# A change to a kernel

A Trainium2 kernel in raw Bass. Each change is traced through the code before it is run; then its result is given, and at the end why.

## The inputs

From the reference program:

~~~python
D_MODEL = 1024
BATCH = 1
SEQ = 512
DEPTH = 1
HEAD_DIM = 64
A_Q_HEADS = 6
A_KV_HEADS = 2
A_GROUPS = A_Q_HEADS // A_KV_HEADS
B_Q_HEADS = 6
B_KV_HEADS = 2
B_GROUPS = B_Q_HEADS // B_KV_HEADS
M_HEADS = 4
N_MEM = 256
GRID_W = 64
Q_BLOCK = 128
WINDOW = 128
ROPE_THETA = 10000.0
N_BRANCHES = 3
N_EXPERTS = 32
TOP_K = 4
D_EXPERT = D_MODEL
SWIGLU_ALPHA = 1.702
SWIGLU_LIMIT = 7.0
MOE_BLOCK = 128
EPS = 1e-6
A_Q = A_Q_HEADS * HEAD_DIM
A_KV = A_KV_HEADS * HEAD_DIM
B_Q = B_Q_HEADS * HEAD_DIM
B_KV = B_KV_HEADS * HEAD_DIM
M_Q = M_HEADS * HEAD_DIM
GATE_W = N_BRANCHES * D_MODEL
IN_WIDTH = A_Q + 2 * A_KV + B_Q + 2 * B_KV + M_Q + GATE_W
kernel_name = "hybrid_gated_gqa_window_memory_moe_encoder"
_drawn_inputs = setup_inputs
def setup_inputs(seed: int = 0) -> dict:
    key = jax.random.key(seed)
    ks = jax.random.split(key, 24)
    f32 = jnp.float32
    w = lambda k, shape, fan_in: jax.random.normal(k, shape, f32) * fan_in ** -0.5
    gain = lambda k, shape: 1.0 + 0.02 * jax.random.normal(k, shape, f32)
    small = lambda k, shape, sc: sc * jax.random.normal(k, shape, f32)
    L = DEPTH
    return {
        "x": jax.random.normal(ks[0], (BATCH, SEQ, D_MODEL), f32),
        "mem": jax.random.normal(ks[1], (BATCH, N_MEM, D_MODEL), f32),
        "norm_mix": gain(ks[2], (L, D_MODEL)),
        "w_in": w(ks[3], (L, D_MODEL, IN_WIDTH), D_MODEL),
        "q_norm_a": gain(ks[4], (L, HEAD_DIM)),
        "k_norm_a": gain(ks[5], (L, HEAD_DIM)),
        "sink_b": small(ks[6], (L, B_Q_HEADS), 0.5),
        "norm_mem": gain(ks[7], (L, D_MODEL)),
        "w_mem_kv": w(ks[8], (L, D_MODEL, 2 * M_Q), D_MODEL),
        "w_branch_a": w(ks[9], (L, A_Q, D_MODEL), A_Q),
        "w_branch_b": w(ks[10], (L, B_Q, D_MODEL), B_Q),
        "w_branch_m": w(ks[11], (L, M_Q, D_MODEL), M_Q),
        "w_out": w(ks[12], (L, D_MODEL, D_MODEL), D_MODEL),
        "norm_ffn": gain(ks[13], (L, D_MODEL)),
        "w_router": w(ks[14], (L, D_MODEL, N_EXPERTS), D_MODEL),
        "b_router": small(ks[15], (L, N_EXPERTS), 0.01),
        "w_gate_up": w(ks[16], (L, N_EXPERTS, D_MODEL, 2 * D_EXPERT), D_MODEL),
        "b_gate_up": small(ks[17], (L, N_EXPERTS, 2 * D_EXPERT), 0.02),
        "w_down": w(ks[18], (L, N_EXPERTS, D_EXPERT, D_MODEL), D_EXPERT),
        "b_down": small(ks[19], (L, N_EXPERTS, D_MODEL), 0.02),
        "norm_final": gain(ks[20], (D_MODEL,)),
    }
def setup_inputs(seed=0):
    import zlib
    import numpy as np
    out = dict(_drawn_inputs(seed))
    spreads = {}
    factors = {'norm_mix': 3.018,
     'q_norm_a': 6.422,
     'k_norm_a': 7.023,
     'sink_b': 61.576,
     'norm_mem': 5.471,
     'b_gate_up': 18.361,
     'b_down': 21.312,
     'norm_final': 8.678,
     'norm_ffn': 4.428,
     'b_router': 6.634}
    for name, (base, spread) in spreads.items():
        noise = np.random.default_rng([zlib.crc32(name.encode()), seed]).standard_normal(out[name].shape)
        drawn = base * np.exp(spread * noise) if base else spread * noise
        out[name] = __import__('jax').numpy.asarray(drawn.astype(out[name].dtype))
    for name, factor in factors.items():
        out[name] = (out[name] * factor).astype(out[name].dtype)
    return out
~~~

## The kernel

This version passes the check below. Parts that the changes do not touch are left out, as marked.

~~~python
from contextlib import ExitStack
import numpy as np
import concourse.bass as bass
from concourse import mybir
ALU = mybir.AluOpType
ACT = mybir.ActivationFunctionType
AX_X = mybir.AxisListType.X
F32 = mybir.dt.float32
F32R = mybir.dt.float32r
BF16 = mybir.dt.bfloat16
I32 = mybir.dt.int32
U32 = mybir.dt.uint32
P = 128
D = 1024
SEQ = 512
TB = SEQ // P
KD = D // P
N_MEM = 256
MB = N_MEM // P
HD = 64
N_Q = 6
GROUPS = 3
M_HEADS = 4
GRID_W = 64
EPS = 1e-6
SCALE = HD ** -0.5
MASKED = -1e30
N_EXP = 32
TOP_K = 4
ALPHA = 1.702
LIMIT = 7.0
SLOTS = 96
MAX_JOBS = (SEQ * TOP_K + N_EXP * (SLOTS - 1)) // SLOTS + 1
MOST_BLOCKS = -(-SEQ // SLOTS)
MIN_PAIRS = SEQ * TOP_K // SLOTS // 2
NJ = MAX_JOBS + MAX_JOBS % 2 + 1
CHOICES = TB * TOP_K
LIMIT_SIG = LIMIT * ALPHA
QA, KA, VA = 0, 384, 512
QB, KB, VB = 640, 1024, 1152
QM, GATES = 1280, 1536
COLS = 512
UNIT = KD * COLS
W_ROPE = 4 * TB * HD
def constants():
    pos = np.arange(SEQ, dtype=np.int32)
    def cos_sin(p, d):
        inv = np.float32(10000.0) ** (-np.arange(0, d, 2, dtype=np.float32) / np.float32(d))
        ang = p.astype(np.float32)[:, None] * inv[None, :].astype(np.float32)
        c, s = np.cos(ang), np.sin(ang)
        return np.concatenate([c, c], 1), np.concatenate([-s, s], 1)
    row_c, row_s = cos_sin(pos // GRID_W, HD // 2)
    col_c, col_s = cos_sin(pos % GRID_W, HD // 2)
# ... lines 54 to 63 left out
    before = (p[:, None] < p[None, :]).astype(np.float32)
# ... lines 65 to 67 left out
    fixed = np.concatenate([np.eye(P), counter, cols, before, mask_prev, mask_next], 1)
    return np.ascontiguousarray(fixed.astype(np.float32)), np.ascontiguousarray(rope.astype(np.float32))
class Tally:
    def __init__(self, eng, sem, start=0):
        self.eng, self.sem, self.n = eng, sem, start
    def inc(self, ins):
        ins.then_inc(self.sem, 1)
        self.n += 1
    def link(self, ins):
        self.inc(ins)
        self.eng.wait_ge(self.sem, self.n)
def encoder_kernel(nc, x, mem, norm_mix, w_in, q_norm_a, k_norm_a, sink_b, norm_mem, w_mem_kv,
                   w_branch_a, w_branch_b, w_branch_m, w_out, norm_ffn, w_router, b_router,
                   w_gate_up, b_gate_up, w_down, b_down, norm_final, fixed, rope, out):
    ctx = ExitStack()
    with ctx:
        KIB = 1024
        base = -(-nc.sbuf_base // 32) * 32
        ctx.enter_context(nc.sbuf_tensor("whole_sbuf", [P, (nc.sbuf_usable_end - base - 64) // 4], F32))
        def sb(name, shape, dt, at):
            return nc.alloc_sbuf_tensor_at(name, shape, dt, offset=base + at)
        def sem(name):
            return ctx.enter_context(nc.semaphore(name))
# ... lines 91 to 126 left out
        def small(name, shape, dt):
            nonlocal at
            t = sb(name, shape, dt, at)
            size = int(np.prod(shape[1:])) * (2 if dt == BF16 else 4)
            at += -(-size // 32) * 32
            return t
        band = small("band", [P, 3, P], BF16)
        bias_mark = sb("bias_mark", [1, 1], F32, 206 * KIB + 1824)
# ... lines 135 to 164 left out
        before = small("before", [P, P], F32)
# ... lines 166 to 197 left out
        A_AT = (96, 104, 64, 72, 80, 88, 32, 40, 48, 56, 144, 152)
        a_w = [sb(f"a_w{i}", [P, 2 * D], F32, at * KIB) for i, at in enumerate(A_AT)]
        l_w = [sb(f"l_w{i}", [P, 2 * D], F32R, at * KIB) for i, at in enumerate(A_AT)]
        h_w = [sb(f"h_w{i}", [P, 2 * D], F32R, at * KIB) for i, at in enumerate((0, 8, 16, 24, 128, 136, 112, 120))]
# ... lines 202 to 237 left out
        LAST_BANK = (0, 2, 6, 4)
        ps = ctx.enter_context(nc.psum_tensor("ps", [P, 8, 512], F32))
        h2_rows = nc.dram_tensor("h2_rows", (SEQ + SLOTS, D), F32).ap()
        x_rows = nc.dram_tensor("x_rows", (SEQ + SLOTS, D), F32).ap()
# ... lines 242 to 253 left out
        first_in = sem("first_in")
        part_in = [sem(f"part_in{i}") for i in range(12)]
        x2_in = sem("x2_in")
        router_in = sem("router_in")
# ... lines 258 to 364 left out
        def kview(t, k, n):
            return t[:, 0:k * n].rearrange("p (k n) -> p k n", k=k)
        def unit_parts(u):
            r = kview(raw[u % 2], KD, COLS)
            if u < 3:
                return [(r, w_in_k[:, :, u * COLS:(u + 1) * COLS])]
            if u == 3:
                return [(r, w_kv_k)]
            if u >= 16:
                return [(r, w_out_k[:, :, (u - 16) * COLS:(u - 15) * COLS])]
            half, branch = (u - 4) // 2 // 3, (u - 4) // 2 % 3
            if u % 2 == 0:
                c = GATES + branch * D + half * COLS
                return [(r, w_in_k[:, :, c:c + COLS])]
            n = slice(half * COLS, (half + 1) * COLS)
            if branch == 2:
                return [(r[:, 0:2, :], w_branch_m[0].rearrange("(k p) n -> p k n", p=P)[:, :, n])]
            w = (w_branch_a, w_branch_b)[branch][0].rearrange("(g j d) n -> g d j n", g=2, d=HD)
            return [(r[HD * g:HD * (g + 1), 0:GROUPS, :], w[g][:, :, n]) for g in range(2)]
        UNITS = 18
        BANK = [6 if u == 3 else 4 * (u % 2) for u in range(18)]
        UNIT_K = [KD] * 4 + [KD, 3, KD, 3, KD, 2] * 2 + [KD, KD]
        UNIT_TB = [TB, TB, TB, MB] + [TB] * 14
        GEMMS = [0]
# ... lines 389 to 394 left out
        def halves(u):
            mid = (UNIT_K[u] + 1) // 2
            return ((0, mid), (mid, UNIT_K[u]))
        def split_high(act, u, parts=(0, 1)):
            if u >= 2:
                act.wait_ge(gemm_ps, GEMMS[u - 1])
            for n in parts:
                a, b = halves(u)[n]
                act.wait_ge(*((first_in, 16) if u == a == 0 else (raw_in[u % 2], RAW_BASE[u])))
                nc.scalar.activation(wh[u % 2][:, a * COLS:b * COLS], raw[u % 2][:, a * COLS:b * COLS],
                                     ACT.Copy).then_inc(wh_done, 1)
        def split_low(dve, u, parts=(0, 1)):
            for n in parts:
                a, b = halves(u)[n]
                dve.wait_ge(wh_done, 2 * u + n + 1)
                nc.vector.tensor_tensor(wl[u % 2][:, a * COLS:b * COLS], raw[u % 2][:, a * COLS:b * COLS],
                                        wh[u % 2][:, a * COLS:b * COLS].bitcast(F32), ALU.subtract).then_inc(wl_done, 1)
        TWO_HEADS = [("a", j, j) for j in range(GROUPS)]
        TWO_HEADS += [("m", GROUPS + j, 2 * GROUPS + j) for j in range(M_HEADS // 2)]
        TWO_HEADS += [("b", j, GROUPS + j) for j in range(GROUPS)]
        NP = len(TWO_HEADS)
        STEPS = NP * TB
        FIRST_B = TB * (GROUPS + M_HEADS // 2)
        WIDTH = {"m": N_MEM, "a": SEQ, "b": 3 * P}
        ITEMS = [("k", KA, None), ("q", QA, 0), ("q", QA + P, 1), ("q", QA + 2 * P, 2),
                 ("q", QM, 3), ("m", None, 5), ("q", QM + P, 4),
                 ("q", QB, 0), ("k", KB, None), ("q", QB + P, 1), ("q", QB + 2 * P, 2)]
        ITEM_AT = {2: 4, 3: 5, 6: 6, 10: 7, 11: 8, 14: 9, 18: 10}
        ITEMS_OF = [2, 3, 4, 6, 7, 9, 10, 11]
        ITEM_STEP = {n: s for s, n in ITEM_AT.items()}
        def window(qb):
            lo, hi = max(qb - 1, 0), min(qb + 2, TB)
            return lo, hi, lo - (qb - 1)
        wgu = w_gate_up[0].rearrange("e (k p) n -> e p k n", p=P)
        wdn = w_down[0].rearrange("e (k p) n -> e p k n", p=P)
        DN_PARTS = KD // 2
        PARTS, A_SLOTS, H_SLOTS = KD + DN_PARTS, 12, 8
        H_LEAD, LOW_LEAD = 8, 7
        W1, G1 = 2 * UNITS, GEMMS[UNITS]
        def value(i, per_pair, plus):
            return i * (2 * per_pair) + plus
        def stream(b, p):
            return KD + b * PARTS + p
        def wait_raw(eng, i, m):
            eng.wait_ge(part_in[m % A_SLOTS], i * 32 + 16 * (m // A_SLOTS + 1))
        def wait_high(eng, i, m):
            eng.wait_ge(wh_done, i * (2 * PARTS) + (W1 + m + 1))
        def wait_low(eng, i, m):
            eng.wait_ge(wl_done, i * (2 * PARTS) + (W1 + m + 1))
        def wait_part(eng, i, m):
            eng.wait_ge(gemm_ps, i * (2 * PARTS) + (G1 + m + 1))
        block = ctx.enter_context(nc.Block())
        @block.sync
        def _(sp):
            sp.dma_start(ident[:], fixed[:, 0:P]).then_inc(ident_in, 16)
            def load_unit(u):
                if u >= 2:
                    sp.wait_ge(wl_done, 2 * (u - 1))
                for dst, src in unit_parts(u):
                    sp.dma_start(dst, src).then_inc(raw_in[u % 2], 16)
            mid = KD // 2
            sp.dma_start(kview(raw[0], KD, COLS)[:, 0:mid, :], w_in_k[:, 0:mid, 0:COLS]).then_inc(first_in, 16)
            for t in range(TB):
                sp.dma_start(x_sb[:, t, 0:COLS], x[0, t * P:(t + 1) * P, 0:COLS]).then_inc(x_left_in[t], 16)
            for t in range(TB):
                sp.dma_start(x_sb[:, t, COLS:], x[0, t * P:(t + 1) * P, COLS:]).then_inc(x_right_in[t], 16)
            sp.dma_start(kview(raw[0], KD, COLS)[:, mid:, :], w_in_k[:, mid:, 0:COLS]).then_inc(raw_in[0], 16)
            load_unit(1)
            for t in range(MB):
                sp.dma_start(mem_sb[:, t, :], mem[0, t * P:(t + 1) * P, :]).then_inc(mem_in, 16)
            sp.dma_start(rope_sb[:].rearrange("p a t d -> p (a t d)"), rope[:, 0:W_ROPE // 2]).then_inc(rope_in, 16)
            for h in range(8):
                gain = q_norm_a if h < N_Q else k_norm_a
                sp.dma_start(head_gain[:, h, :], gain.to_broadcast([P, HD])).then_inc(rope_in, 16)
            sp.dma_start(sinks[:], sink_b.to_broadcast([P, N_Q])).then_inc(rope_in, 16)
            for u in range(2, UNITS):
                load_unit(u)
                if u == 5:
                    sp.wait_ge(gemm_ps, GEMMS[4])
                    sp.dma_start(rope_b[:].rearrange("p a t d -> p (a t d)"), rope[:, W_ROPE // 2:]).then_inc(rope_b_in, 16)
            sp.wait_ge(y_ps, STEPS)
            sp.dma_start(ffn_gain[:], norm_ffn.to_broadcast([P, D])).then_inc(router_in, 16)
            sp.wait_ge(gemm_ps, GEMMS[16])
            sp.dma_start(router_w[:], w_router[0].rearrange("(k p) e -> p k e", p=P)).then_inc(router_in, 16)
            sp.dma_start(router_b[:], b_router.to_broadcast([P, N_EXP])).then_inc(router_in, 16)
            sp.dma_start(before[:], fixed[:, 2 * P + 8:3 * P + 8]).then_inc(router_in, 16)
            sp.wait_ge(gated_done, 6 * TB)
            sp.wait_ge(merge_done, 4 * TB)
            sp.wait_ge(bias_ready, 1)
            for t in range(TB):
                sp.dma_start(x2[:, t, :], x[0, t * P:(t + 1) * P, :]).then_inc(x2_in, 16)
            def load_gu(e, m, k):
                sp.dma_start(a_w[m % A_SLOTS][:], wgu[e, :, k, :]).then_inc(part_in[m % A_SLOTS], 16)
            def load_dn(e, m, q):
                sp.dma_start(a_w[m % A_SLOTS][:].rearrange("p (k n) -> p k n", k=2), wdn[e, :, 2 * q:2 * q + 2, :]).then_inc(part_in[m % A_SLOTS], 16)
            for k in (0, 1):
                load_gu(0, k, k)
            for n in range(2):
                sp.wait_ge(wl_done, 2 * (UNITS - 1 + n))
                for k in (2 + 2 * n, 3 + 2 * n):
                    load_gu(0, k, k)
            sp.dma_start(h2_rows[SEQ:SEQ + SLOTS, :], x[0, 0:SLOTS, :]).then_inc(rows_out, 16)
            sp.wait_ge(gemm_ps, GEMMS[UNITS - 1])
            for k in (6, 7):
                load_gu(0, k, k)
            for t in range(TB):
                sp.wait_ge(x2_done, TB + t + 1)
                sp.dma_start(x_rows[t * P:(t + 1) * P, :], x2[:, t, :]).then_inc(rows_out, 16)
                sp.wait_ge(h2_done, t + 1)
                sp.dma_start(h2_rows[t * P:(t + 1) * P, :], h2[:, t, :]).then_inc(rows_out, 16)
            sp.wait_ge(gemm_ps, G1)
            sp.wait_ge(table_ready, 1)
            sp.wait_ge(xg_in[0], 16)
            pairs_but_one = sp.value_load(job_table[0:1, 1, 1:2], min_val=MIN_PAIRS - 1, max_val=NJ // 2 - 1)
            with sp.Fori(0, pairs_but_one) as i:
                for b in range(2):
                    e_gu = sp.value_load(job_table[0:1, 0, bass.ds(i * 2 + b + 1, 1)], min_val=0, max_val=N_EXP - 1)
                    e_dn = sp.value_load(job_table[0:1, 0, bass.ds(i * 2 + b, 1)], min_val=0, max_val=N_EXP - 1)
                    for k in range(KD):
                        wait_part(sp, i, stream(b, k) - A_SLOTS)
                        load_gu(e_gu, stream(b, k), k)
                    for q in range(DN_PARTS):
                        wait_part(sp, i, stream(b, KD + q) - A_SLOTS)
                        load_dn(e_dn, stream(b, KD + q), q)
            e_last = [sp.value_load(job_table[0:1, 0, bass.ds(pairs_but_one * 2 + b, 1)], min_val=0, max_val=N_EXP - 1) for b in range(2)]
            for p in range(PARTS + DN_PARTS):
                m = stream(0, p)
                wait_part(sp, pairs_but_one, m - A_SLOTS)
                if p < KD:
                    load_gu(e_last[1], m, p)
                else:
                    load_dn(e_last[(p - KD) // DN_PARTS], m, (p - KD) % DN_PARTS)
            wait_part(sp, pairs_but_one, stream(0, KD - 1))
            sp.dma_start(final_gain[:], norm_final.rearrange("(a n) -> a n", a=1).to_broadcast([P, D])).then_inc(fgain_in, 16)
            for t in range(TB):
# ... lines 530 to 541 left out
        def _(act):
# ... lines 543 to 564 left out
            def take_mem():
                for q in range(KD // 2):
                    act.wait_ge(tr_ps, KD + q + 1)
                    for k in (2 * q, 2 * q + 1):
                        ins = nc.scalar.activation(mem_hi[:, k, :], ps[:, 4 + q, (k % 2) * N_MEM:(k % 2 + 1) * N_MEM], ACT.Identity,
                                                   scale=gains[:, KD + k:KD + k + 1])
                    ins.then_inc(h_hi_done, 1)
            def take_proj(u, pieces, row=0):
                for t in range(UNIT_TB[u]):
                    if u == 0 and t == 2:
                        take_mem()
                    act.wait_ge(gemm_ps, GEMMS[u] + t + 1)
                    for dst, a, b in pieces(t):
                        src, n = ps[:, BANK[u] + t, a:b], b - a
                        if n == N_Q * HD:
                            dst = dst.rearrange("p (j g d) -> p g j d", g=2, d=HD)
                            src = src.rearrange("p (g j d) -> p g j d", g=2, d=HD)
                        ins = nc.scalar.activation(dst, src, ACT.Copy, scale=row_rstd[:, row + t:row + t + 1])
                    ins.then_inc(proj_done, 1)
# ... lines 584 to 591 left out
            def take_item(n):
                kind, _, slot = ITEMS[n]
                bank = 4 + n % 2 if n < 4 else 6 + (ITEM_STEP[n] // TB + 1) % 2
                act.wait_ge(qk_ps, n + 1)
                nc.scalar.activation(k_t[:] if kind == "k" else q_t[:, slot, :], ps[:, bank, :], ACT.Copy).then_inc(qk_done, 1)
            def exps(s):
                kind = TWO_HEADS[s // TB][0]
                w = WIDTH[kind]
                act.wait_ge(max_ready, s + 1)
                if s >= 2:
                    act.wait_ge(pt_ps, 2 * (s - 1))
                for g in range(2):
                    nc.scalar.activation(probs[:, 2 * (s % 2) + g, 0:w], ps[:, 2 * (s % 2) + g, 0:w], ACT.Exp, bias=neg_max[:, s % 2, g:g + 1],
                                         scale=SCALE, accum_out=row_sum[:, s % 2, g:g + 1]).then_inc(exp_done, 1)
                if kind == "b":
                    act.wait_ge(arg_ready, s - FIRST_B + 1)
                    nc.scalar.activation(sink_exp[:, s % 2, :], sink_arg[:, s % 2, :], ACT.Exp).then_inc(sink_done, 1)
            def take_probs_t(s):
                kind, qb = TWO_HEADS[s // TB][0], s % TB
                lo, hi = window(qb)[:2] if kind == "b" else (0, WIDTH[kind] // P)
                if s >= 2:
                    act.wait_ge(y_ps, s - 1)
                for g in range(2):
                    act.wait_ge(pt_ps, 2 * s + g + 1)
                    nc.scalar.activation(probs_t[:, s % 2, g, lo:hi, :], ps[:, 4 + g, 0:(hi - lo) * P].rearrange("p (c q) -> p c q", q=P),
                                         ACT.Copy).then_inc(pt_done, 1)
            def take_y(n):
                act.wait_ge(y_ps, TB * (n + 1))
                nc.scalar.activation(y_t[:, TWO_HEADS[n][2], :], ps[:, 6 + n % 2, :], ACT.Copy).then_inc(y_done, 1)
# ... lines 621 to 639 left out
            def take_merged(ks):
                for k in ks:
                    act.wait_ge(mt_ps, k + 1)
                    nc.scalar.activation(h_hi[:, k, :], ps[:, k, :], ACT.Copy).then_inc(m_hi_done, 1)
            for i in range(6):
                g = 4 + 2 * i
                for t in range(TB):
                    act.wait_ge(gemm_ps, GEMMS[g] + t + 1)
                    if i:
                        act.wait_ge(gated_done, TB * (i - 1) + t + 1)
                    nc.scalar.activation(gate_sb[:, t, :], ps[:, t, :], ACT.Sigmoid, scale=row_rstd[:, t:t + 1]).then_inc(gate_done, 1)
                if i == 5:
                    take_merged(range(KD // 2))
                split_high(act, g + 2)
                split_high(act, g + 3)
            take_merged(range(KD // 2, KD))
            def square(t):
                act.wait_ge(x2_done, TB + t + 1)
                if t:
                    act.wait_ge(sq2_done, t)
                nc.scalar.activation(ps[:, 2:4, :], x2[:, t, :].rearrange("p (a n) -> p a n", a=2), ACT.Square,
                                     accum_out=row_ss[:, t:t + 1]).then_inc(sq2_done, 1)
            def root(t):
                act.wait_ge(ms2_ready, t + 1)
                nc.scalar.activation(row_rt[:, t:t + 1], row_ms[:, t:t + 1], ACT.Sqrt).then_inc(rt2_ready, 1)
            def take_x2(t):
                act.wait_ge(x2t_ps, t + 1)
                if t:
                    act.wait_ge(lg_ps, t)
                nc.scalar.activation(x2_t[:, 4:8, :], ps[:, 1, :].rearrange("p (k m) -> p k m", k=4),
                                     ACT.Copy).then_inc(x2t_a, 1)
            def moe_high(i, m):
                wait_raw(act, i, m)
                if m >= H_SLOTS or not isinstance(i, int):
                    wait_part(act, i, m - H_SLOTS)
                nc.scalar.activation(h_w[m % H_SLOTS][:], a_w[m % A_SLOTS][:], ACT.Copy).then_inc(wh_done, 1)
            act.wait_ge(gemm_ps, GEMMS[17])
            for m in range(2):
                moe_high(0, m)
            for t in range(TB):
                square(t)
                take_x2(t)
                root(t)
            act.wait_ge(gemm_ps, G1)
            moe_high(0, 2)
            for t in range(TB):
                act.wait_ge(top_ready, t + 1)
                nc.scalar.activation(top_e[:, t, :], top_v[:, t, 0:TOP_K], ACT.Exp, bias=top_neg[:, t:t + 1],
                                     accum_out=top_sum[:, t:t + 1]).then_inc(top_exp, 1)
            def of_two_banks(n):
                return ps[:, n:n + 2, 0:4 * SLOTS]
            def name_gu(j):
                nc.scalar.activation(expert_gu[:], job_hot_b[:, bass.ds(j, 1)].to_broadcast([P, P]), ACT.Copy).then_inc(expert_gu_ready, 1)
            def take_xt(j):
                act.wait_ge(x_ps, j + 1)
                nc.scalar.activation(xt_hi.rearrange("p (h k) m -> p h (k m)", h=2), of_two_banks(6), ACT.Copy).then_inc(xt_hi_done, 1)
            def take_act(j):
                act.wait_ge(at_ps, j + 1)
                nc.scalar.activation(at_hi.rearrange("p (h k) m -> p h (k m)", h=2), of_two_banks(6), ACT.Copy).then_inc(at_hi_done, 1)
            def sigmoid(j, between=None):
                nc.scalar.activation(sg_sb[:].rearrange("p (h n) -> p h n", h=2), ps[0:SLOTS, 0:2, :], ACT.Relu, bias=limits[0:SLOTS, 0:1],
                                     scale=-1.0).then_inc(under_limit, 1)
                if between:
                    between()
                act.wait_ge(under_limit, j + 1)
                nc.scalar.activation(sg_sb[:], sg_sb[:], ACT.Sigmoid, bias=limits[0:SLOTS, 1:2], scale=-ALPHA).then_inc(sg_ready, 1)
            def keep_gate(j, b):
                nc.scalar.activation(y_gate[:, b:b + 1], slot_gates[:, bass.ds(j, 1)], ACT.Copy).then_inc(gate_kept, 1)
            def take_y(j, b):
                act.wait_ge(gate_kept, j + 1)
                act.wait_ge(added, j * 16 + 16)
                nc.scalar.activation(y_sb[:].rearrange("p (h n) -> p h n", h=2), ps[0:SLOTS, 4:6, :], ACT.Copy,
                                     scale=y_gate[:, b:b + 1]).then_inc(y_ready, 1)
            for m in (3, 4, 5):
                moe_high(0, m)
            act.wait_ge(limits_ready, 1)
            nc.scalar.activation(mark_act[:], ones[0:1, 0:1], ACT.Copy).then_inc(y_ready, 1)
# ... lines 717 to 720 left out
            for m in (6, 7):
                moe_high(0, m)
            act.wait_ge(gate_t_ps, 1)
            nc.scalar.activation(gate_t[:], ps[:, 4, 0:P], ACT.Copy).then_inc(gate_t_ready, 1)
            for p in range(4):
                if p == 1:
                    act.wait_ge(hot_b_ready, 1)
                    name_gu(1)
                moe_high(0, p + H_LEAD)
            wait_part(act, 0, KD - 1)
            sigmoid(0, lambda: take_xt(1))
            for p in range(4, KD):
                moe_high(0, p + H_LEAD)
            act.wait_ge(slots_ready, 1)
            pairs_but_one = act.value_load(job_table[0:1, 1, 1:2], min_val=MIN_PAIRS - 1, max_val=NJ // 2 - 1)
            with act.Fori(0, pairs_but_one) as i:
                for b in range(2):
                    j = i * 2 + b
                    for p in range(PARTS):
                        if p == 2:
                            take_act(j)
                        if p == KD - 1:
                            wait_part(act, i, stream(b, p))
                            sigmoid(j + 1)
                        if p == KD + 1:
                            take_xt(j + 2)
                        moe_high(i, stream(b, p) + H_LEAD)
                        if p == 0:
                            keep_gate(j, b)
                        if p == 1:
                            name_gu(j + 2)
                    take_y(j, b)
            for p in range(KD):
                if p == 2:
                    take_act(pairs_but_one * 2)
                if p == KD - 1:
                    wait_part(act, pairs_but_one, stream(0, p))
                    sigmoid(pairs_but_one * 2 + 1)
                moe_high(pairs_but_one, stream(0, p) + H_LEAD)
                if p == 0:
                    keep_gate(pairs_but_one * 2, 0)
            wait_part(act, pairs_but_one, stream(0, PARTS - 1))
            take_act(pairs_but_one * 2 + 1)
            take_y(pairs_but_one * 2, 0)
            keep_gate(pairs_but_one * 2 + 1, 1)
            nc.scalar.activation(mark_act[:], ones[0:1, 0:1], ACT.Sqrt).then_inc(gate_kept, 1)
            act.wait_ge(gate_kept, pairs_but_one * 2 + 3)
            wait_part(act, pairs_but_one, stream(0, PARTS + DN_PARTS - 1))
            for n in range(2):
                nc.scalar.activation(y_hi_last[:, n * COLS:(n + 1) * COLS], ps[0:SLOTS, 4 + n, :], ACT.Copy,
                                     scale=y_gate[:, 1:2]).then_inc(y_hi_ready, 1)
            for t in range(TB):
                act.wait_ge(xf_ready, t + 1)
                nc.scalar.activation(xf_squares[:], xf[:, t, :], ACT.Square, accum_out=f_ss[:, t:t + 1]).then_inc(fsq_done, 1)
                act.wait_ge(fsq_done, t + 1)
                nc.scalar.activation(f_rt[:, t:t + 1], f_ss[:, t:t + 1], ACT.Sqrt, bias=limits[:, 2:3], scale=1.0 / D).then_inc(frt_ready, 1)
        @block.gpsimd
        def _(pool):
            step = Tally(pool, pool_chain)
            pool.dma_start(band[:, 0:2, :], fixed[:, 3 * P + 8:5 * P + 8].rearrange("p (a n) -> p a n", a=2)).then_inc(band_in, 16)
            pool.dma_start(ident_b[:], fixed[:, 0:P]).then_inc(band_in, 16)
            nc.gpsimd.memset(ones[:], 1.0)
            nc.gpsimd.memset(band[:, 2, :], MASKED).then_inc(ones_ready, 1)
            pool.wait_ge(y_ps, STEPS)
            for n in range(4):
                pool.dma_start(bias_f[N_EXP * n:N_EXP * (n + 1), :], b_gate_up[0][:, n * COLS:(n + 1) * COLS]).then_inc(bias_in, 16)
# ... lines 787 to 790 left out
            def mark(n):
                pool.wait_ge(marked, n)
                nc.gpsimd.tensor_tensor(mark_sb[:], ones[0:1, 0:1], ones[0:1, 0:1], ALU.mult).then_inc(marked, 1)
            def keep_row(row, j):
                nc.gpsimd.tensor_tensor(row, slot_rows[:, bass.ds(j, 1)], no_rows[:], ALU.add).then_inc(rows_kept, 1)
            def gather(s, rows):
                nc.gpsimd.indirect_dma_start(out=xg[s][:], out_offset=None, in_=h2_rows,
                                             in_offset=bass.IndirectOffsetOnAxis(ap=rows, axis=0),
                                             bounds_check=SEQ - 1, oob_is_err=False).then_inc(xg_in[s], 16)
            def add_rows(s):
                nc.gpsimd.indirect_dma_start(out=x_rows, out_offset=bass.IndirectOffsetOnAxis(ap=sum_row[:, s:s + 1], axis=0),
                                             in_=y_sb[:], in_offset=None, bounds_check=SEQ - 1, oob_is_err=False,
                                             compute_op=ALU.add).then_inc(added, 16)
            pool.dma_start(x_rows[SEQ:SEQ + SLOTS, :], x[0, 0:SLOTS, :]).then_inc(added, 16)
# ... lines 805 to 821 left out
            def spread(v, n):
                return v.rearrange("p (c a) -> p c a", a=1).to_broadcast([P, CHOICES, n])
            pool.wait_ge(hots_ready, 2)
            step.link(nc.gpsimd.tensor_tensor(job_vals[:, :, 0, :], job_hots[:], spread(dest_vals[:, :, 0], NJ), ALU.mult))
# ... lines 826 to 834 left out
            def scatter(j, b):
                pool.wait_ge(y_ready, j + 2)
                pool.wait_ge(added, j * 16 + 16)
                mark(j * 3 + 4)
                add_rows(b)
# ... lines 840 to 860 left out
        def _(dve):
# ... lines 862 to 899 left out
            def rotate(t, c0, table, by_cos, by_sin, groups):
# ... lines 901 to 911 left out
                if table is rope_b and t == TB - 1:
                    total.then_inc(rope_done, 1)
                else:
                    step.link(total)
            for t in range(TB):
# ... lines 917 to 920 left out
            def of_pair(v, j):
                return v[:].rearrange("p (g j) -> p j g", g=2)[:, j, :]
            def maxima(s):
                kind, j, _ = TWO_HEADS[s // TB]
                dve.wait_ge(score_ps, s + 1)
                m = head_max[:, s % 2, :]
                step.link(nc.vector.tensor_reduce(m, ps[:, 2 * (s % 2):2 * (s % 2) + 2, 0:WIDTH[kind]], AX_X, ALU.max))
                if kind == "b":
                    step.link(nc.vector.tensor_tensor(m, m, of_pair(sinks8, j), ALU.max))
                nc.vector.tensor_scalar(neg_max[:, s % 2, :], m, -SCALE, None, ALU.mult).then_inc(max_ready, 1)
                if kind == "b":
                    dve.wait_ge(max_ready, s + 1)
                    nc.vector.tensor_tensor(sink_arg[:, s % 2, :], neg_max[:, s % 2, :], of_pair(sinks, j), ALU.add).then_inc(arg_ready, 1)
            def normalise(s):
                kind = TWO_HEADS[s // TB][0]
                total = row_sum[:, s % 2, :]
                dve.wait_ge(exp_done, 2 * s + 2)
                if kind == "b":
                    dve.wait_ge(sink_done, s - FIRST_B + 1)
                    step.link(nc.vector.tensor_tensor(total, total, sink_exp[:, s % 2, :], ALU.add))
                step.link(nc.vector.reciprocal(row_inv[:, s % 2, :], total))
                for g in range(2):
                    p = probs[:, 2 * (s % 2) + g, 0:WIDTH[kind]]
                    nc.vector.tensor_scalar(p, p, row_inv[:, s % 2, g:g + 1], None, ALU.mult).then_inc(probs_ready, 1)
# ... lines 945 to 959 left out
            def take_merged(ks):
                for k in ks:
                    dve.wait_ge(m_hi_done, k + 1)
                    nc.vector.tensor_tensor(h_lo[:, k, :], ps[:, k, :], h_hi[:, k, :].bitcast(F32), ALU.subtract).then_inc(m_lo_done, 1)
            for i in range(6):
                half, branch = i // 3, i % 3
                if i == 5:
                    take_merged(range(KD // 2))
                    split_low(dve, 16, (0,))
                else:
                    split_low(dve, 6 + 2 * i)
                for t in range(TB):
                    dve.wait_ge(gemm_ps, GEMMS[5 + 2 * i] + t + 1)
                    dve.wait_ge(gate_done, TB * i + t + 1)
                    m = merged[:, t, half * COLS:(half + 1) * COLS]
                    if branch == 0:
                        nc.vector.tensor_tensor(m, ps[:, 4 + t, :], gate_sb[:, t, :], ALU.mult).then_inc(gated_done, 1)
                        continue
                    adds = TB * (2 * half + branch - 1) + t
                    if adds:
                        dve.wait_ge(merge_done, adds)
# ... lines 981 to 987 left out
            def moe_low(i, m):
                wait_high(dve, i, m)
                nc.vector.tensor_tensor(l_w[m % A_SLOTS][:], a_w[m % A_SLOTS][:], h_w[m % H_SLOTS][:].bitcast(F32),
                                        ALU.subtract).then_inc(wl_done, 1)
            def add_x(n, t):
                dve.wait_ge(gemm_ps, GEMMS[16 + n] + t + 1)
                v = x2[:, t, n * COLS:(n + 1) * COLS]
                nc.vector.tensor_tensor(v, v, ps[:, 4 * n + t, :], ALU.add).then_inc(x2_done, 1)
            def norm_h2(t):
                dve.wait_ge(sq2_done, t + 1)
                nc.vector.tensor_scalar(row_ms[:, t:t + 1], row_ss[:, t:t + 1], 1.0 / D, EPS, ALU.mult, ALU.add).then_inc(ms2_ready, 1)
                dve.wait_ge(rt2_ready, t + 1)
                step.link(nc.vector.reciprocal(row_rstd[:, t:t + 1], row_rt[:, t:t + 1]))
                nc.vector.scalar_tensor_tensor(out=h2[:, t, :], in0=x2[:, t, :], scalar=row_rstd[:, t:t + 1], in1=ffn_gain[:],
                                               op0=ALU.mult, op1=ALU.mult).then_inc(h2_done, 1)
            def take_x2(t):
                dve.wait_ge(x2t_ps, t + 1)
                if t:
                    dve.wait_ge(lg_ps, t)
                nc.vector.tensor_copy(x2_t[:, 0:4, :], ps[:, 0, :].rearrange("p (k m) -> p k m", k=4)).then_inc(x2t_d, 1)
            def take_top(t):
                dve.wait_ge(lg_ps, t + 1)
                step.link(nc.vector.scalar_tensor_tensor(out=logits[:, t, :], in0=ps[:, 4 + t, 0:N_EXP], scalar=row_rstd[:, t:t + 1], in1=router_b[:],
                                                         op0=ALU.mult, op1=ALU.add))
                step.link(nc.vector.max(top_v[:, t, :], logits[:, t, :]))
                step.inc(nc.vector.max_index(top_i[:, t, :], top_v[:, t, :], logits[:, t, :]))
                nc.vector.tensor_scalar(top_neg[:, t:t + 1], top_v[:, t, 0:1], -1.0, None, ALU.mult).then_inc(top_ready, 1)
            experts = counter[:, 0:N_EXP].rearrange("p (e k) -> p e k", k=1).to_broadcast([P, N_EXP, TOP_K])
            def choose(t):
                dve.wait_ge(dve_chain, step.n)
                step.link(nc.vector.tensor_copy(top_if[:, t, :], top_i[:, t, :]))
                step.link(nc.vector.tensor_tensor(one_hot[:, t, :, :], experts,
                                                  top_if[:, t:t + 1, 0:TOP_K].to_broadcast([P, N_EXP, TOP_K]), ALU.is_equal))
                step.link(nc.vector.tensor_reduce(chosen[:, t, :], one_hot[:, t, :, :], AX_X, ALU.add))
                ins = nc.vector.tensor_tensor(chosen_sum[:, t + 1, :], chosen_sum[:, t, :], chosen[:, t, :], ALU.add)
                if t == TB - 1:
                    ins.then_inc(chosen_ready, 1)
                else:
                    step.inc(ins)
            dve.wait_ge(router_in, 64)
# ... lines 1028 to 1091 left out
            def number_hots():
                dve.wait_ge(dve_chain, step.n)
                dve.wait_ge(rows_out, 16 * (1 + 2 * TB))
                nc.vector.tensor_tensor(job_hots[:], counter[:, 0:NJ].rearrange("p (a j) -> p a j", a=1).to_broadcast([P, CHOICES, NJ]),
                                        dest_jobf[:].rearrange("p (c a) -> p c a", a=1).to_broadcast([P, CHOICES, NJ]), ALU.is_equal).then_inc(hots_ready, 1)
                nc.vector.tensor_tensor(slot_hot[:], counter[:, 0:SLOTS].rearrange("p (a j) -> p a j", a=1).to_broadcast([P, CHOICES, SLOTS]),
                                        dest_slot[:].rearrange("p (c a) -> p c a", a=1).to_broadcast([P, CHOICES, SLOTS]), ALU.is_equal).then_inc(hots_ready, 1)
                step.link(nc.vector.tensor_tensor(place_hot[:], one_hot[:], dest_vals[:, :, 1].rearrange("p (t e k) -> p t e k", t=TB, e=1)
                                                  .to_broadcast([P, TB, N_EXP, TOP_K]), ALU.mult))
                nc.vector.tensor_reduce(gate_e[:], place_hot[:], AX_X, ALU.add).then_inc(gate_e_ready, 1)
            def take_slots():
                dve.wait_ge(slots_ps, 1)
                step.inc(nc.vector.tensor_copy(slot_gates[:], ps[0:SLOTS, 5, NJ:2 * NJ]))
                step.link(nc.vector.tensor_scalar(row_miss[:], ps[0:SLOTS, 5, 0:NJ], 0.0, cols[0:SLOTS, 4:5], ALU.is_equal, ALU.mult))
                nc.vector.scalar_tensor_tensor(out=slot_rows[:], in0=row_miss[:], scalar=-1.0, in1=ps[0:SLOTS, 5, 0:NJ],
                                               op0=ALU.add, op1=ALU.add).then_inc(slots_ready, 1)
            def low_xt(j):
                dve.wait_ge(xt_hi_done, j + 1)
                nc.vector.tensor_tensor(xt_lo.rearrange("p (h k) m -> p h (k m)", h=2), ps[:, 6:8, 0:4 * SLOTS],
                                        xt_hi.bitcast(F32).rearrange("p (h k) m -> p h (k m)", h=2), ALU.subtract).then_inc(xt_lo_done, 1)
            def low_act(j):
                dve.wait_ge(at_hi_done, j + 1)
                nc.vector.tensor_tensor(at_lo.rearrange("p (h k) m -> p h (k m)", h=2), ps[:, 6:8, 0:4 * SLOTS],
                                        at_hi.bitcast(F32).rearrange("p (h k) m -> p h (k m)", h=2), ALU.subtract).then_inc(at_lo_done, 1)
            def clamp(j):
                nc.vector.tensor_scalar(act_sb[:].rearrange("p (h n) -> p h n", h=2), ps[0:SLOTS, 2:4, :], LIMIT, -LIMIT,
                                        ALU.min, ALU.max).then_inc(l_ready, 1)
            def activate(j):
                dve.wait_ge(sg_ready, j + 1)
                sg = sg_sb[:].rearrange("p (h n) -> p h n", h=2)
                nc.vector.scalar_tensor_tensor(out=sg, in0=ps[0:SLOTS, 0:2, :], scalar=LIMIT, in1=sg,
                                               op0=ALU.min, op1=ALU.mult).then_inc(gs_ready, 1)
                dve.wait_ge(l_ready, j + 1)
                dve.wait_ge(gs_ready, j + 1)
                nc.vector.scalar_tensor_tensor(out=act_sb[:], in0=act_sb[:], scalar=1.0, in1=sg_sb[:],
                                               op0=ALU.add, op1=ALU.mult).then_inc(act_ready, 1)
# ... lines 1128 to 1151 left out
            with dve.Fori(0, pairs_but_one) as i:
                for b in range(2):
                    j = i * 2 + b
                    for p in range(PARTS):
                        if p == 2:
                            low_act(j)
                        if p == KD - 1:
                            wait_part(dve, i, stream(b, p))
                            clamp(j + 1)
                        if p == KD + 1:
                            low_xt(j + 2)
                        moe_low(i, stream(b, p) + LOW_LEAD)
                        if p == KD - 1:
                            activate(j + 1)
            for p in range(KD + 1):
                if p == 2:
                    low_act(pairs_but_one * 2)
                if p == KD - 1:
                    wait_part(dve, pairs_but_one, stream(0, p))
                    clamp(pairs_but_one * 2 + 1)
                if p == KD:
                    activate(pairs_but_one * 2 + 1)
                moe_low(pairs_but_one, stream(0, p) + LOW_LEAD)
            low_act(pairs_but_one * 2 + 1)
            dve.wait_ge(at_ps, pairs_but_one * 2 + 2)
# ... lines 1177 to 1188 left out
            def add_last(t):
                dve.wait_ge(xf_in[t], 16)
                dve.wait_ge(last_ps, t + 1)
                v = xf[:, t, :].rearrange("p (h n) -> p h n", h=2)
                nc.vector.tensor_tensor(v, v, ps[:, LAST_BANK[t]:LAST_BANK[t] + 2, :], ALU.add).then_inc(xf_ready, 1)
            def norm(t, halves=1):
                dve.wait_ge(frt_ready, t + 1)
                step.link(nc.vector.reciprocal(f_rstd[:, t:t + 1], f_rt[:, t:t + 1]))
                w = D // halves
                for n in range(halves):
                    v = xf[:, t, n * w:(n + 1) * w]
                    nc.vector.scalar_tensor_tensor(out=v, in0=v, scalar=f_rstd[:, t:t + 1], in1=final_gain[:, n * w:(n + 1) * w],
                                                   op0=ALU.mult, op1=ALU.mult).then_inc(out_ready, 1)
            add_last(0)
            add_last(1)
            for t in range(TB):
                if t + 2 < TB:
                    add_last(t + 2)
                norm(t, 2 if t == TB - 1 else 1)
        @block.tensor
        def _(pe):
            def three(bank, hi, lo, w_hi, w_lo, start, stop):
                nc.tensor.matmul(bank, hi, w_hi, start=start, stop=False)
                nc.tensor.matmul(bank, hi, w_lo, start=False, stop=False)
                return nc.tensor.matmul(bank, lo, w_hi, start=False, stop=stop)
            def gemm(u, hi, lo, free, ks=None, ready=None, between=None):
                n_k = UNIT_K[u]
                ks = ks or range(n_k)
                mid = halves(u)[0][1]
                h_w, l_w = kview(wh[u % 2], n_k, COLS), kview(wl[u % 2], n_k, COLS)
                for t in range(UNIT_TB[u]):
                    free(t)
                    for k in ks:
                        if t == 0 and ready:
                            ready(k)
                        if t == 0 and k in (0, mid):
                            pe.wait_ge(wl_done, 2 * u + (2 if k else 1))
                        if between:
                            between(t, k)
                        m = slice(t * P, (t + 1) * P)
                        last = three(ps[:, BANK[u] + t, :], hi[:, k, m], lo[:, k, m], h_w[:, k, :], l_w[:, k, :], k == 0, k == n_k - 1)
                    if ks[-1] == n_k - 1:
                        last.then_inc(gemm_ps, 1)
            def turn(bank, col, src):
                n = src.shape[0]
                return nc.tensor.transpose(ps[0:src.shape[1], bank, col:col + n], src, ident[0:n, 0:n])
            pe.wait_ge(ident_in, 16)
            pe.wait_ge(gains_in, 48)
            turn(0, 0, gain_rows[:]).then_inc(tr_ps_gain, 1)
            pe.wait_ge(gains_ready, 1)
            def warm_up(bank, n):
                for _ in range(n):
                    nc.tensor.matmul(ps[:, bank, 3 * P:4 * P], ones[:], ones[:], start=True, stop=True)
            pe.wait_ge(ones_ready, 1)
            warm_up(7, 8)
            def turn_x(ks, arrived):
                for t in range(TB):
                    pe.wait_ge(arrived[t], 16)
                    for k in ks:
                        last = turn(k, t * P, x_sb[:, t, k * P:(k + 1) * P])
                        if t == TB - 1:
                            last.then_inc(tr_ps, 1)
            def turn_right(t, k):
                if t == TB // 2 and k == 0:
                    turn_x(range(KD // 2, KD), x_right_in)
# ... lines 1254 to 1265 left out
            def item(n):
                kind, c0, _ = ITEMS[n]
                if n < 4:
                    bank = 4 + n % 2
                    if n >= 2:
                        pe.wait_ge(qk_done, n - 1)
                else:
                    at_pair = ITEM_STEP[n] // TB
                    bank = 6 + (at_pair + 1) % 2
# ... lines 1275 to 1281 left out
                for c in range(TB):
                    src = kv_mem[:, c % 2, (c // 2) * P:(c // 2 + 1) * P] if kind == "m" else proj[:, c, c0:c0 + P]
                    last = turn(bank, c * P, src)
                last.then_inc(qk_ps, 1)
# ... lines 1286 to 1315 left out
            def turn_probs(s):
                kind, qb = TWO_HEADS[s // TB][0], s % TB
                lo, hi, off = window(qb) if kind == "b" else (0, WIDTH[kind] // P, 0)
                for g in range(2):
                    pe.wait_ge(probs_ready, 2 * s + g + 1)
                    if s:
                        pe.wait_ge(pt_done, 2 * (s - 1) + g + 1)
                    elif g == 0:
                        pe.wait_ge(qk_done, 4)
                    for c in range(hi - lo):
                        last = turn(4 + g, c * P, probs[:, 2 * (s % 2) + g, (off + c) * P:(off + c + 1) * P])
                    last.then_inc(pt_ps, 1)
# ... lines 1328 to 1350 left out
            def first_scores(t, k):
                if t and k == 0:
                    for n in (2, 3):
                        item(n)
                    scores(0)
                    scores(1)
# ... lines 1357 to 1370 left out
            def turn_merged(ks, free):
                if ks[0]:
                    pe.wait_ge(merge_done, 4 * TB)
                for k in ks:
                    free(k)
                    for t in range(TB):
                        last = turn(k, t * P, merged[:, t, k * P:(k + 1) * P])
                    last.then_inc(mt_ps, 1)
            for i in range(6):
                def gate_bank(t):
                    if i == 0:
                        pe.wait_ge(exp_done, 2 * STEPS)
                    else:
                        pe.wait_ge(gate_done, TB * (i - 1) + t + 1)
                def branch_bank(t):
                    if i == 0:
                        pe.wait_ge(y_lo_done, 1)
                    else:
                        pe.wait_ge(gated_done, TB * (i - 1) + t + 1)
# ... lines 1390 to 1399 left out
            def turn_x2(t):
                pe.wait_ge(x2_done, TB + t + 1)
                if t:
                    pe.wait_ge(x2t_a, t)
                    pe.wait_ge(x2t_d, t)
                for k in range(KD):
                    last = turn(k // 4, (k % 4) * P, x2[:, t, k * P:(k + 1) * P])
                last.then_inc(x2t_ps, 1)
            def route(t):
                pe.wait_ge(router_g_ready, 1)
                pe.wait_ge(x2t_a, t + 1)
                pe.wait_ge(x2t_d, t + 1)
                for k in range(KD):
                    last = nc.tensor.matmul(ps[:, 4 + t, 0:N_EXP], x2_t[:, k, :], router_g[:, k, :], start=k == 0, stop=k == KD - 1)
                last.then_inc(lg_ps, 1)
            def router_between(t, k):
                if t and k == 2:
                    turn_x2(t - 1)
                if t and k == 5:
                    route(t - 1)
            def stay_awake(n):
                for _ in range(n):
                    nc.tensor.matmul(ps[:, 5, 0:P], ones[:], ones[:], start=True, stop=True)
# ... lines 1423 to 1445 left out
            def slot_tables(k):
                if k == 4:
                    pe.wait_ge(vals_ready, 1)
                    for c in range(CHOICES):
                        last = nc.tensor.matmul(ps[0:SLOTS, 5, 0:2 * NJ], slot_hot[:, c, :], job_vals[:, c, :, :].rearrange("p v j -> p (v j)"),
                                                start=c == 0, stop=c == CHOICES - 1)
                    last.then_inc(slots_ps, 1)
                    pe.wait_ge(gate_e_ready, 1)
                    turn(4, 0, gate_e[:].rearrange("p t e -> p (t e)")).then_inc(gate_t_ps, 1)
            def turn_tokens(s):
                for k in range(KD):
                    last = turn(6 + k // 4, (k % 4) * SLOTS, xg[s][:, k * P:(k + 1) * P])
                last.then_inc(x_ps, 1)
            def turn_act(j):
                pe.wait_ge(act_ready, j + 1)
                for k in range(KD):
                    last = turn(6 + k // 4, (k % 4) * SLOTS, act_sb[:, k * P:(k + 1) * P])
                last.then_inc(at_ps, 1)
            def chunk(both, part, k):
                w = SLOTS if part and k == KD - 1 else P
                at = (part * KD + k) * SLOTS
                return both[:].rearrange("p a m -> p (a m)")[:, at:at + w], w
# ... lines 1468 to 1517 left out
                    def last_act(k):
                        if k == 1:
                            turn_act(j)
                    def next_tokens(q):
                        if q == 0:
                            pe.wait_ge(xg_in[b], i * 16 + 32)
                            turn_tokens(b)
# ... lines 1525 to 1529 left out
            def last_act_but_one(k):
                if k == 1:
                    turn_act(j)
            def last_act_of_all(q):
                if q == 2:
                    turn_act(j + 1)
# ... lines 1536 to 1539 left out
            def down_biases(blocks):
                for n in range(2):
                    for t in blocks:
                        rows = slice(N_EXP * t, N_EXP * (t + 1))
                        nc.tensor.matmul(ps[:, LAST_BANK[t] + n, :], gate_t[rows, :], down_bias[rows, n * COLS:(n + 1) * COLS],
                                         start=True, stop=False)
            def last_rows(t, y_part, n):
                last = nc.tensor.matmul(ps[:, LAST_BANK[t] + n, :], token_hot[:, t, :], y_part[:, n * COLS:(n + 1) * COLS],
                                        start=False, stop=y_part is y_lo_last)
                if y_part is y_lo_last and n == 1:
                    last.then_inc(last_ps, 1)
# ... lines 1551 to 1567 left out
_INS = ["x", "mem", "norm_mix", "w_in", "q_norm_a", "k_norm_a", "sink_b", "norm_mem", "w_mem_kv", "w_branch_a", "w_branch_b",
        "w_branch_m", "w_out", "norm_ffn", "w_router", "b_router", "w_gate_up", "b_gate_up", "w_down", "b_down", "norm_final"]
def kernel(**inputs):
# ... lines 1571 to 1575 left out
    for name, a in [(n, inputs[n]) for n in _INS] + [("fixed", fixed), ("rope", rope)]:
        a = np.ascontiguousarray(a)
        arrays[f"in_{name}"] = a
        args.append(nc.dram_tensor(f"in_{name}", a.shape, mybir.dt.from_np(a.dtype), kind="ExternalInput").ap())
    out = nc.dram_tensor("out_x", (1, SEQ, D), F32, kind="ExternalOutput").ap()
# ... lines 1581 to 1584 left out
~~~

## The check

Each version is built for the chip and then run in the instruction-level simulator with its race detector on. The run must end, and the outputs must be finite and agree with the reference within bounds. A version can fail by a data race, a semaphore race, a deadlock, NaN or inf, wrong values, a read of memory that it has not written, or a refusal by the build. The simulator fills memory that was never written with NaN and refuses most reads of bytes that still belong to an earlier tile. The race detector takes semaphore waits and drains, with what follows from them, as order. Queue order serves between TensorE's matmuls and transposes, except in the row-tile case below; on another engine it does not order a compute instruction's write after an earlier compute instruction's read, whatever the distance. It also counts as data races, when nothing orders them, two engines on one PSUM bank and 32-partition quadrant, reads included; two matmuls from different row tiles of one tiling mode into one bank and quadrant; and two Pool instructions in which different Q7 cores both read or both write the same 16 partitions, the cores being counted from each operand's start partition. A wait on an engine's compute instruction covers its earlier compute instructions. Most reads of SBUF or PSUM bytes last written under another tensor's name are refused, padding included.

## Change 1, to the kernel above

~~~diff
--- before.py
+++ after.py
@@ -435,8 +435,13 @@
             return i * (2 * per_pair) + plus
         def stream(b, p):
             return KD + b * PARTS + p
-        def wait_raw(eng, i, m):
-            eng.wait_ge(part_in[m % A_SLOTS], i * 32 + 16 * (m // A_SLOTS + 1))
+        def landings(m):
+            of_gate_up = m < KD or (m - KD) % PARTS < KD
+            return 32 if of_gate_up else 16
+        def wait_raw(eng, i, m, last_down=False):
+            once = sum(landings(n) for n in range(m % A_SLOTS, m, A_SLOTS)) + (16 if last_down else landings(m))
+            again = 0 if isinstance(i, int) else 2 * landings(m)
+            eng.wait_ge(part_in[m % A_SLOTS], i * again + once)
         def wait_high(eng, i, m):
             eng.wait_ge(wh_done, i * (2 * PARTS) + (W1 + m + 1))
         def wait_low(eng, i, m):
@@ -484,7 +489,9 @@
             for t in range(TB):
                 sp.dma_start(x2[:, t, :], x[0, t * P:(t + 1) * P, :]).then_inc(x2_in, 16)
             def load_gu(e, m, k):
-                sp.dma_start(a_w[m % A_SLOTS][:], wgu[e, :, k, :]).then_inc(part_in[m % A_SLOTS], 16)
+                for n in range(2):
+                    half = slice(n * D, (n + 1) * D)
+                    sp.dma_start(a_w[m % A_SLOTS][:, half], wgu[e, :, k, half]).then_inc(part_in[m % A_SLOTS], 16)
             def load_dn(e, m, q):
                 sp.dma_start(a_w[m % A_SLOTS][:].rearrange("p (k n) -> p k n", k=2), wdn[e, :, 2 * q:2 * q + 2, :]).then_inc(part_in[m % A_SLOTS], 16)
             for k in (0, 1):
@@ -668,8 +675,8 @@
                     act.wait_ge(lg_ps, t)
                 nc.scalar.activation(x2_t[:, 4:8, :], ps[:, 1, :].rearrange("p (k m) -> p k m", k=4),
                                      ACT.Copy).then_inc(x2t_a, 1)
-            def moe_high(i, m):
-                wait_raw(act, i, m)
+            def moe_high(i, m, last_down=False):
+                wait_raw(act, i, m, last_down)
                 if m >= H_SLOTS or not isinstance(i, int):
                     wait_part(act, i, m - H_SLOTS)
                 nc.scalar.activation(h_w[m % H_SLOTS][:], a_w[m % A_SLOTS][:], ACT.Copy).then_inc(wh_done, 1)
@@ -756,7 +763,7 @@
                 if p == KD - 1:
                     wait_part(act, pairs_but_one, stream(0, p))
                     sigmoid(pairs_but_one * 2 + 1)
-                moe_high(pairs_but_one, stream(0, p) + H_LEAD)
+                moe_high(pairs_but_one, stream(0, p) + H_LEAD, p + H_LEAD >= PARTS)
                 if p == 0:
                     keep_gate(pairs_but_one * 2, 0)
             wait_part(act, pairs_but_one, stream(0, PARTS - 1))
~~~

### Trace

1. The hunks, in order.
 - Hunk 1: `landings(m)` is new. `wait_raw` gains `last_down`, and its threshold on `part_in[m % A_SLOTS]` becomes `i * again + once`.
 - Hunk 2: `load_gu` issues two DMAs, for columns 0:1024 and 1024:2048 of `a_w[m % 12]`. Each adds 16 to the slot's semaphore.
 - Hunk 3: `moe_high` passes `last_down` through to `wait_raw`.
 - Hunk 4: the ACT tail passes `p + H_LEAD >= PARTS` as `last_down`.
 - Buffers touched: the 12 `a_w` tensors. Semaphores: the 12 `part_in`. No PSUM, tag or address changes.

2. Constants: KD = 8, DN_PARTS = 4, PARTS = 12, A_SLOTS = 12, H_LEAD = 8, and `stream(b, p)` = 8 + 12b + p. One `Fori` trip carries 24 parts, so each slot is filled twice. The parts on SP are as follows.
 - Prologue: m = 0..7, gate/up, slots 0..7.
 - Trip, b = 0: m = 8..15 gate/up in slots 8..11 and 0..3; m = 16..19 down in slots 4..7.
 - Trip, b = 1: m = 20..27 gate/up in slots 8..11 and 0..3; m = 28..31 down in slots 4..7.
 - Tail, `for p in range(PARTS + DN_PARTS)`: m = 8..15 gate/up, m = 16..19 down, m = 20..23 down in slots 8..11.

 Only the tail's m = 20..23 differ in kind from a trip's m = 20..23.

3. Does `landings` name the right kind? `m < KD or (m - KD) % PARTS < KD` gives 32 for 0..7, 8..15, 20..27 and 32..39, and 16 for 16..19 and 28..31. `load_gu` now adds 2 × 16 and `load_dn` adds 16. The two agree everywhere except in the tail's m = 20..23, which is taken up in step 7.

4. Prologue waits, with the Python integer i = 0 and `again` = 0.
 - m = 0..7: the sum over `range(m, m, 12)` is empty, so once = 32. Two DMAs have raised the semaphore by 32.
 - m = 8..11 (slots 8..11, no prologue load): 32, met by trip 0's first loads.
 - m = 12..15 (slots 0..3): 32 + 32 = 64, namely the prologue's 32 and trip 0's 32.

 ACT's prologue calls `moe_high(0, p + H_LEAD)` for p = 0..7, hence exactly m = 8..15. Trip 0 exists on SP, since MIN_PAIRS - 1 = 2048 // 96 // 2 - 1 = 9. These match.

5. Loop waits. ACT calls `moe_high(i, stream(b, p) + H_LEAD)`, so m runs over 16..39. The slot's rise per trip has to equal `again` = 2 × `landings(m)`.
 - Slots 4..7 take two down parts per trip: 32. Their m are 16..19 and 28..31, so `again` = 32. Trip 0, slot 4: m = 16 waits for 32 + 16 = 48; m = 28 waits for 32 + 16 + 16 = 64. The count is the prologue's 32, then 48, then 64.
 - Slots 8..11 take two gate/up parts: 64. m = 20 waits for i·64 + 32 + 32 = i·64 + 64. m = 32 waits for i·64 + 96, which is (i+1)·64 + 32, the next trip's first load.
 - Slots 0..3: m = 24 waits for i·64 + 32 + 32 + 32 = i·64 + 96. m = 36 waits for i·64 + 128 = (i+1)·64 + 64, the next trip's m = 12.

 Middle trip, i = 5: slot 4 at m = 16 waits for 5·32 + 48 = 208, and its loads give 32 + 5·32 + 16 = 208. Slot 9 at m = 21 waits for 5·64 + 64 = 384, and its loads give 5·64 + 32 + 32 = 384.

6. Last trip, i = N - 1 with N = `pairs_but_one`: m = 32 waits for N·64 + 32 and m = 36 for N·64 + 64. SP issues these as the tail's m = 8 and m = 12, both through `load_gu`. Each completes with 32, on the base of N·64 for slot 8 and N·64 + 32 for slot 0. They match.

7. Tail. `for p in range(KD)` calls `moe_high(pairs_but_one, 16 + p, p + 8 >= 12)`.
 - p = 0..3: m = 16..19, flag false. Threshold N·32 + 32 + 16. The semaphore has the prologue's 32, N·32 from the loop, and 16 from the tail's down load. Equal.
 - p = 4..7: m = 20..23, flag true. once = `landings(8)` + 16 = 48, and `again` = 2 × `landings(20)` = 64. Threshold N·64 + 48. Slot 8 has N·64 from the loop, 32 from the tail's m = 8 and 16 from `load_dn(e_last[1], ...)`. Equal.

 The flag changes only the last term, leaving the trip multiplier at 64. That is right, because slots 8..11 held only gate/up parts in the loop. A wrong value here would have hung or let ACT in early; neither follows.

8. Does `isinstance(i, int)` classify tail and loop correctly? The loop variable and the result of `value_load` are runtime values: `bass.ds(pairs_but_one * 2 + b, 1)` uses the latter as an expression. m is always a Python integer, so `range(m % A_SLOTS, m, A_SLOTS)` and `landings` evaluate at build time. `i * again` is runtime times integer, as `i * 32` was.

9. Two DMAs share one semaphore. Could a wait be met by the wrong increments? The Trainium skill (DMA page) warns that a later DMA's early engine completions can fill an earlier one's count, and that a partial value does not say which bytes landed. Here each threshold is the total of everything issued to that slot so far, so both halves must be complete. The next fill cannot contribute: SP first does `wait_part(sp, i, stream(b, k) - A_SLOTS)` on `gemm_ps`. The route to that count from the old part, partly through left-out PE lines, passes `wl_done`, `wh_done` and ACT's `wait_raw`. The printed links are `wait_high` in `moe_low` and `wait_raw` in `moe_high`. No printed wait for a gate/up part uses a half-way count such as 16 above a previous total.

10. Bytes and overlap. The destinations are [128, 1024] fp32 at columns 0:1024 and 1024:2048: disjoint, 4 KiB each, together the full 8 KiB of the slot. `wgu[e, :, k, half]` has the same 1024 columns, D = 1024, so source and destination shapes match. `h_w` and `moe_low` read the whole `a_w`, and both halves are freshly written under that name, replacing the previous `l_w` bytes at the same address. Both DMAs stand behind the same SP waits as the single one did, so the write-after-read order of old slot users holds for both halves. In the prologue the waits precede each `load_gu` call, hence both DMAs of it.

11. Legality. The DMA is HWDGE from SP, fp32 to fp32, with 128 partitions outermost and contiguous rows; one 4 KiB run per partition is far from 65,535 descriptors per engine. Dynamic `e` is used as before. Names: `half` and `n` are local to `load_gu`, and the `half` in the DVE block is a separate scope. Nothing printed calls `load_gu` or `moe_high` with old assumptions. The largest count, with N up to NJ // 2 - 1 = 26, is 26·64 + 128 = 1792; the Trainium skill does not state a semaphore maximum.

12. Deadlock: no new wait is added and no SP wait moves. Each threshold is reached exactly by loads that SP issues under unchanged conditions, so no cycle is formed. Lines 717 to 720 of ACT and most PE lines of the expert loop are left out; any other use of `part_in` there cannot be judged.

13. Weighing: no fault was found. The riskiest access is ACT's read of slots 8..11 in the tail, where a down part follows gate/up parts. It closes by `(16 if last_down else landings(m))` with `again` = 64, giving N·64 + 48. The forecast is that the version passes.

Verdict before the run: it passes the check (chance of passing: 94 in 100).

### Result

The version passed the check. It also gave the right result on a Trainium2 chip.

## Why change 1 passed

A near version deadlocked:

~~~text
DeadlockException: Deadlock detected!
simulate(): machine quiescent with 22 timeline(s) still parked — deadlock:
  The program has branches, so an instruction said to be still to come may never run.
  Core 0: ACT is stuck at I-1871 (RegisterAlu, just before kernel.py:682): part_in8 (Sem128) is 1008 and must be >= 1024. Everything found on this core that adds to it has ru
~~~

From that version to this one:

~~~diff
--- before.py
+++ after.py
@@ -439,6 +439,6 @@
             of_gate_up = m < KD or (m - KD) % PARTS < KD
             return 32 if of_gate_up else 16
-        def wait_raw(eng, i, m):
-            once = sum(landings(n) for n in range(m % A_SLOTS, m + 1, A_SLOTS))
+        def wait_raw(eng, i, m, last_down=False):
+            once = sum(landings(n) for n in range(m % A_SLOTS, m, A_SLOTS)) + (16 if last_down else landings(m))
             again = 0 if isinstance(i, int) else 2 * landings(m)
             eng.wait_ge(part_in[m % A_SLOTS], i * again + once)
@@ -676,6 +676,6 @@
                 nc.scalar.activation(x2_t[:, 4:8, :], ps[:, 1, :].rearrange("p (k m) -> p k m", k=4),
                                      ACT.Copy).then_inc(x2t_a, 1)
-            def moe_high(i, m):
-                wait_raw(act, i, m)
+            def moe_high(i, m, last_down=False):
+                wait_raw(act, i, m, last_down)
                 if m >= H_SLOTS or not isinstance(i, int):
                     wait_part(act, i, m - H_SLOTS)
@@ -764,5 +764,5 @@
                     wait_part(act, pairs_but_one, stream(0, p))
                     sigmoid(pairs_but_one * 2 + 1)
-                moe_high(pairs_but_one, stream(0, p) + H_LEAD)
+                moe_high(pairs_but_one, stream(0, p) + H_LEAD, p + H_LEAD >= PARTS)
                 if p == 0:
                     keep_gate(pairs_but_one * 2, 0)
~~~

The riskiest place is the tail on ACT. There `m = 20..23` are down parts, one DMA each, whereas the same `m` in a loop trip are gate/up parts, two DMAs each. `landings(m)` looks only at `m`, so it says 32 for both.

`(16 if last_down else landings(m))` corrects only that last term, while `again` stays `2 * landings(m)` = 64, which is what slots 8 to 11 gained per trip. With N = `pairs_but_one`, slot 8 holds N·64 from the loop, 32 from the tail's m = 8 and 16 from `load_dn`: N·64 + 48, exactly the threshold.

The near version summed `landings(n)` up to `m + 1` and so waited for N·64 + 64. Its message fits with N = 15: 960 + 48 = 1008 reached, 960 + 64 = 1024 wanted, on `part_in8`. SP had no further load for that slot, so ACT was parked for good and 22 timelines stopped.

The rule comes from the code and the message: a wait must not exceed what its semaphore will ever receive. The Trainium skill (DMA page) gives the other side: several DMAs sharing a semaphore are covered only by their full count. Exact totals meet both. The version also ran correctly on the chip.

The trace in hindsight. The forecast was right, and by the real cause. Step 7 decided it: it singled out the tail's m = 20..23 and reached N·64 + 48, which the near version's 1008 confirms.

One number is false, in step 11: "The largest count, with N up to NJ // 2 - 1 = 26, is 26·64 + 128 = 1792". The loop's last i is 25, so m = 36 waits for 25·64 + 128 = 1728, and slot 0 ends at 32 + 26·64 + 32 = 1728. Nothing depended on it.

Step 9's chain to `gemm_ps` and step 12 rested partly on left-out PE and ACT lines. The run settles the open doubts about those lines for this input.

To carry over. When one load kind is split into several DMAs on a shared slot semaphore, recount the epilogue separately: a part index that means gate/up in the loop may mean down in the tail, changing the last term but not the per-trip step.
